# A change to a kernel

A Trainium2 kernel in raw Bass. Each change is traced through the code before it is run; then its result is given, and at the end why.

## The inputs

From the reference program:

~~~python
D_MODEL = 1024
BATCH = 1
SEQ = 1024
DEPTH = 2
DEC_BATCH = 8
DEC_SEQ = 8
PAST_LEN = 8192
PAGE_SIZE = 128
N_MIXERS = 2
N_RET_LAYERS = (DEPTH + 1) // 2
N_SSM_LAYERS = DEPTH // 2
RET_HEADS = 4
RET_DK = D_MODEL // RET_HEADS
RET_DV = 2 * RET_DK
RET_VW = RET_HEADS * RET_DV
RET_IN = 2 * RET_HEADS * RET_DK + 2 * RET_VW
SSM_DINNER = 2 * D_MODEL
SSM_HEADDIM = 64
SSM_HEADS = SSM_DINNER // SSM_HEADDIM
SSM_GROUPS = 8
SSM_DSTATE = 128
SSM_CONV = 4
SSM_CONVDIM = SSM_DINNER + 2 * SSM_GROUPS * SSM_DSTATE
SSM_IN = 2 * SSM_DINNER + 2 * SSM_GROUPS * SSM_DSTATE + SSM_HEADS
CHUNK = 128
ROPE_BASE = 10000.0
EPS = 1e-6
kernel_name = "retnet_mamba2_interleaved_decode_step"
_drawn_inputs = setup_inputs
def setup_inputs(seed: int = 0) -> dict:
    key = jax.random.key(seed)
    ks = jax.random.split(key, 24)
    nr, ns = N_RET_LAYERS, N_SSM_LAYERS
    f32 = jnp.float32
    dt0 = jnp.exp(jax.random.uniform(ks[17], (ns, SSM_HEADS), f32) * (math.log(0.1) - math.log(0.001)) + math.log(0.001))
    return {
        "x_prompt": jax.random.normal(ks[0], (BATCH, SEQ, D_MODEL), f32),
        "x_sample": jax.random.normal(ks[1], (DEC_BATCH, DEC_SEQ, D_MODEL), f32),
        "state_ret": 0.1 * jax.random.normal(ks[2], (nr, DEC_BATCH, RET_HEADS, RET_DK, RET_DV), f32),
        "state_ssm": 0.1 * jax.random.normal(ks[3], (ns, DEC_BATCH, SSM_HEADS, SSM_DSTATE, SSM_HEADDIM), f32),
        "state_conv": jax.random.normal(ks[4], (ns, DEC_BATCH, SSM_CONV - 1, SSM_CONVDIM), f32),
        "ret_norm": 1.0 + 0.02 * jax.random.normal(ks[5], (nr, D_MODEL), f32),
        "ret_w_in": jax.random.normal(ks[6], (nr, D_MODEL, RET_IN), f32) * D_MODEL ** -0.5,
        "ret_head_norm": 1.0 + 0.02 * jax.random.normal(ks[7], (nr, RET_VW), f32),
        "ret_w_out": jax.random.normal(ks[8], (nr, RET_VW, D_MODEL), f32) * RET_VW ** -0.5,
        "ssm_norm": 1.0 + 0.02 * jax.random.normal(ks[9], (ns, D_MODEL), f32),
        "ssm_w_in": jax.random.normal(ks[10], (ns, D_MODEL, SSM_IN), f32) * D_MODEL ** -0.5,
        "ssm_conv_w": jax.random.normal(ks[11], (ns, SSM_CONV, SSM_CONVDIM), f32) * SSM_CONV ** -0.5,
        "ssm_conv_b": 0.01 * jax.random.normal(ks[12], (ns, SSM_CONVDIM), f32),
        "ssm_dt_bias": dt0 + jnp.log(-jnp.expm1(-dt0)),
        "ssm_a_log": jnp.log(jax.random.uniform(ks[13], (ns, SSM_HEADS), f32, 1.0, 16.0)),
        "ssm_d": 1.0 + 0.02 * jax.random.normal(ks[14], (ns, SSM_HEADS), f32),
        "ssm_gate_norm": 1.0 + 0.02 * jax.random.normal(ks[15], (ns, SSM_DINNER), f32),
        "ssm_w_out": jax.random.normal(ks[16], (ns, SSM_DINNER, D_MODEL), f32) * SSM_DINNER ** -0.5,
        "final_norm": 1.0 + 0.02 * jax.random.normal(ks[18], (D_MODEL,), f32),
    }
def setup_inputs(seed=0):
    import zlib
    import numpy as np
    out = dict(_drawn_inputs(seed))
    spreads = {}
    factors = {'ret_head_norm': 3.385,
     'ssm_conv_b': 3.686,
     'ssm_d': 7.986,
     'ssm_gate_norm': 4.233,
     'final_norm': 2.895}
    for name, (base, spread) in spreads.items():
        noise = np.random.default_rng([zlib.crc32(name.encode()), seed]).standard_normal(out[name].shape)
        drawn = base * np.exp(spread * noise) if base else spread * noise
        out[name] = __import__('jax').numpy.asarray(drawn.astype(out[name].dtype))
    for name, factor in factors.items():
        out[name] = (out[name] * factor).astype(out[name].dtype)
    return out
~~~

## The kernel

This version passes the check below. Parts that the changes do not touch are left out, as marked.

~~~python
import numpy as np
import concourse.bass as bass
from concourse import mybir
from contextlib import ExitStack
F32 = mybir.dt.float32
F32R = mybir.dt.float32r
ALU = mybir.AluOpType
ACT = mybir.ActivationFunctionType
P = 128
D = 1024
SEQ = 1024
DB, DS = 8, 8
NS = DB * DS
T = SEQ + NS
KD = D // P
# ... lines 16 to 19 left out
RH, RDK, RDV = 4, 256, 512
RIN = 2 * RH * RDK + 2 * RH * RDV
INNER = 2 * D
KI = INNER // P
SG, SHG, SDS, SHD = 8, 4, 128, 64
SHEADS = SG * SHG
# ... lines 26 to 78 left out
def phase_heads(nc, sb, ps, sem, A, out):
    PAIRS, KH, HT = RIN // P // 2, KD // 2, T // 2
    HB = HT // 2
    TILES = [(h, P * j, min(P, HT - P * j)) for h in range(2) for j in range((HT + P - 1) // P)]
    NT, NH = len(TILES), len(TILES) // 2
    XB, TP = 4, 3
# ... lines 85 to 87 left out
    B11, T2, B21, T3, T1, T4, B22 = range(7)
    SPLIT = (B11, B21, B22, T3, T1, T2, T4)
    ADDED = {T1: 1, T3: 2, T2: 3, T4: 4}
# ... lines 91 to 94 left out
    with ExitStack() as ctx:
        xh = sb(ctx, "x1hi", [P, 7, KH, HT], F32R)
        with ExitStack() as c:
            xr = sb(c, "x1raw", [P, 7, KH, HT], F32)
        xl = sb(ctx, "x1lo", [P, 7, KH, HT], F32R)
        raw = sb(ctx, "w1raw", [P, 2, KD, P], F32)
# ... lines 101 to 105 left out
        ms, eps = sb(ctx, "x1ms", [P, NT], F32), sb(ctx, "x1eps", [P, 1], F32)
        wh, wl, wr, C = [], [], [], []
        for s in range(2):
            if s == 1:
                with ExitStack() as c:
                    xin = sb(c, "x1in", [P, XB, D], F32)
                    gB = sb(c, "x1gain", [P, D], F32)
                    rawA = sb(c, "x1first", [P, 2, KH, HT], F32)
            wh.append(sb(ctx, f"w1hi{s}", [P, 7, KH, P], F32R))
            with ExitStack() as c:
                wr.append(sb(c, f"w1sum{s}", [P, 7, KH, P], F32))
            wl.append(sb(ctx, f"w1lo{s}", [P, 7, KH, P], F32R))
# ... lines 118 to 122 left out
        x_in = [sem(f"x1_in{t}") for t in range(NT)]
        (ident_in, gain_in, eps_in, squared, log, root, normed, turned, x_raw, x_hi, x22, s1_raw, s3_raw, s2_raw, s4_raw, s_hi,
         xa, xs1, xs3, xs2, xs4, s4_hi) = (sem("x1_" + n) for n in (
             "ident_in", "gain_in", "eps_in", "squared", "log", "root", "normed", "turned", "raw", "hi", "22", "s1_raw", "s3_raw",
             "s2_raw", "s4_raw", "s_hi", "a", "s1", "s3", "s2", "s4", "s4_hi"))
        raw_in, raw_done, added, w_high, w_low, tables_in = (
            sem("w1_" + n) for n in ("raw_in", "raw_done", "added", "high", "low", "tables_in"))
        mm, s1_done, c11, u2_done, u3_done, u4_done, c22, c21, c12, crossed, roped, tanhed, gated = (
            sem("y1_" + n) for n in ("mm", "s1", "c11", "u2", "u3", "u4", "c22", "c21", "c12", "crossed", "roped", "tanhed", "gated"))
# ... lines 132 to 134 left out
        def by_k(t):
            w = TILES[t][2]
            return turn_ps[t % TP][:, 0:KD * w].rearrange("p (a k t) -> p a k t", a=2, k=KH)
# ... lines 138 to 143 left out
        def over_pairs(eng, pair):
            for v in range(PAIRS // 2):
                u = 2 * v
                kind, prev = kinds[u], kinds[u - 1] if v else None
                if v == 0 or v == PAIRS // 2 - 1 or kind != prev:
                    for s in range(2):
                        pair(v, s, kind, prev if s == 0 else kind, u + s == 0, u + s == PAIRS - 1)
                elif kinds[u - 2] != kind or v == 1 or kinds[u - 3] != kind:
                    end = next(e for e in range(v, PAIRS // 2) if e == PAIRS // 2 - 1 or kinds[2 * e] != kind)
                    with eng.Fori(v, end) as w:
                        for s in range(2):
                            pair(w, s, kind, kind, False, False)
        with nc.Block() as block:
            @block.sync
            def _(sp):
                def load_x(t):
                    h, at, w = TILES[t]
                    a, b = h * HT + at, h * HT + at + w
                    if t >= XB:
                        sp.wait_ge(turned, t - XB + 1)
                    if a < SEQ:
                        sp.dma_start(xin[0:min(b, SEQ) - a, t % XB, :], A["x_prompt"][0, a:min(b, SEQ), :]).then_inc(x_in[t], 16)
                    if b > SEQ:
                        n = max(a, SEQ)
                        sp.dma_start(xin[n - a:b - a, t % XB, :], sample[n - SEQ:b - SEQ, :]).then_inc(x_in[t], 16)
                def load_raw(u):
                    for j in range(2):
                        sp.dma_start(raw[:, j, :, :], w_v[:, :, bass.ds((2 * u + j) * P, P)]).then_inc(raw_in, 16)
                def store(u, v, s, kind):
                    for j in range(2):
                        if kind == "copy":
                            sp.wait_ge(c12 if j else c11, u + 1)
                            sp.wait_ge(c22 if j else c21, u + 1)
                        if kind == "rope":
                            sp.wait_ge(roped, 2 * u + 2)
                        if kind == "gate":
                            sp.wait_ge(gated, 4 * u - 4 * kinds.index("gate") + 3 + j)
                        sp.dma_start(out[bass.ds((2 * u + j) * P, P), :], C[s][:, j, :]).then_inc(stored[s], 16)
                def pair(v, s, kind, prev, first, last):
                    u = 2 * v + s
                    if not first:
                        store(u - 1, v - 1 + s, 1 - s, prev)
                    if not isinstance(v, int) or u + 2 < PAIRS:
                        sp.wait_ge(raw_done, u + 2)
                        load_raw(u + 2)
# ... lines 189 to 191 left out
                for t in range(1, XB):
                    load_x(t)
                load_raw(0)
                for t in range(XB, NT):
# ... lines 196 to 198 left out
                sp.wait_ge(squared, NT)
                sp.dma_start(cos[:, :], A["cos"]).then_inc(tables_in, 16)
                sp.dma_start(sin[:, :], A["sin"]).then_inc(tables_in, 16)
                over_pairs(sp, pair)
# ... lines 203 to 206 left out
            def _(pe):
                def part(s, idx, i, at):
                    for k in range(KH):
                        for j, (w, x) in enumerate(((wh, xh), (wh, xl), (wl, xh))):
                            last = nc.tensor.matmul(bank[:, 2 * at + i, 0:HB], w[s][:, idx, k, :],
                                                    x[:, idx, k, i * HB:(i + 1) * HB],
                                                    start=(k == 0 and j == 0), stop=(k == KH - 1 and j == 2))
                    if i == 1:
                        last.then_inc(mm, 1)
                def weights(u, idx):
                    pe.wait_ge(w_low, 7 * u + SPLIT.index(idx) + 1)
                def turn(t):
                    w = TILES[t][2]
                    if t >= TP:
                        pe.wait_ge(*((x_hi, t - TP + 1) if t - TP < NH else (x22, t - TP - NH + 1)))
                    pe.wait_ge(normed, t + 1)
                    for k in range(KD):
                        last = nc.tensor.transpose(turn_ps[t % TP][:, k * w:(k + 1) * w], xin[0:w, t % XB, k * P:(k + 1) * P],
                                                   ident[0:w, 0:w])
                    last.then_inc(turned, 1)
                def first_pair():
                    operand = {A11: xa, A12: xa, A22: x22, S1: xs1, S2: xs2, S3: xs3, S4: xs4}
                    def product(idx, i):
                        weights(0, idx)
                        pe.wait_ge(operand[idx], NH if i else HB // P + 1)
# ... lines 232 to 246 left out
                    for t in range(NT):
# ... lines 248 to 253 left out
                def pair(v, s, kind, prev, first, last):
                    u = 2 * v + s
                    if first:
                        first_pair()
                        return
                    for idx in ORDER:
                        weights(u, idx)
                        if idx == A11:
                            pe.wait_ge(c22, u)
                            pe.wait_ge(u4_done, u)
                        if idx == S2:
                            pe.wait_ge(c12 if isinstance(v, int) and v == 0 else c21, u)
                        if idx == A12:
                            pe.wait_ge(c12, u)
                        if idx == S3:
                            pe.wait_ge(c21 if isinstance(v, int) and v == 0 else u3_done, u)
                        if idx == S1:
                            pe.wait_ge(s1_done, u + 1)
                        if idx == A22:
                            pe.wait_ge(u2_done, u + 1)
                        if idx == S4:
                            pe.wait_ge(c11, u + 1)
                        for i in range(2):
                            part(s, idx, i, SLOT[idx])
                over_pairs(pe, pair)
            @block.scalar
            def _(act):
                def high(u, s, idxs):
                    for idx in idxs:
                        if idx in ADDED:
                            act.wait_ge(added, 4 * u + ADDED[idx])
                            src = wr[s][:, idx, :, :]
                        else:
                            act.wait_ge(raw_in, 32 * u + 32)
                            src = raw[:, 1 if idx == B22 else 0, slice(0, KH) if idx == B11 else slice(KH, KD), :]
                        nc.scalar.activation(wh[s][:, idx, :, :], src, ACT.Copy).then_inc(w_high, 1)
                def split_next(u, s):
                    high(u, s, SPLIT)
                def roots(t):
# ... lines 293 to 295 left out
                    nc.scalar.activation(junk[0:w, 0:D], xin[0:w, t % XB, :], ACT.Square, accum_out=m).then_inc(squared, 1)
# ... lines 297 to 300 left out
                def take(t):
                    act.wait_ge(turned, t + 1)
                    if TILES[t][0] == 0:
                        nc.scalar.activation(rawA[:, :, :, offs(t)], by_k(t), ACT.Copy).then_inc(x_raw, 1)
                        nc.scalar.activation(xh[:, A11:A12 + 1:A12 - A11, :, offs(t)], by_k(t), ACT.Copy).then_inc(x_hi, 1)
                    else:
                        nc.scalar.activation(xh[:, A22, :, offs(t)], by_k(t)[:, 1, :, :], ACT.Copy).then_inc(x_hi, 1)
                def high_sums(t):
                    n = t - NH + 1
                    for idx, there in ((S3, s3_raw), (S2, s2_raw), (S1, s1_raw)):
                        act.wait_ge(there, n)
                        nc.scalar.activation(xh[:, idx, :, offs(t)], xr[:, idx, :, offs(t)], ACT.Copy).then_inc(s_hi, 1)
                    act.wait_ge(s4_raw, n)
                    nc.scalar.activation(xh[:, S4, :, offs(t)], xr[:, S4, :, offs(t)], ACT.Copy).then_inc(s4_hi, 1)
                def save_first(u):
                    act.wait_ge(mm, 7 * u + 1)
                    nc.scalar.activation(s1, slot(0), ACT.Copy).then_inc(s1_done, 1)
                def tanh(u, s, n, tile, half, there):
                    Q = 4 * u - 4 * kinds.index("gate") + n
                    act.wait_ge(there, u + 1)
                    if not isinstance(u, int) or Q > 1:
                        act.wait_ge(gated, Q - 1)
                    nc.scalar.activation(prod[:, n % 2, :], half_of(C[s][:, tile, :], half), ACT.Tanh, scale=0.5).then_inc(tanhed, 1)
                def pair(v, s, kind, prev, first, last):
                    u = 2 * v + s
                    if not first:
                        act.wait_ge(u2_done, u)
                        act.wait_ge(c11, u)
                        save_first(u)
                    if prev == "gate":
                        tanh(u - 1, 1 - s, 3, 1, 0, c12)
                    if not last:
                        if first:
                            act.wait_ge(turned, NT)
                        else:
                            act.wait_ge(mm, 7 * u)
                        split_next(u + 1, 1 - s)
                    if kind == "gate":
                        tanh(u, s, 0, 0, 0, c11)
                        tanh(u, s, 1, 1, 1, c22)
                        tanh(u, s, 2, 0, 1, c21)
                nc.scalar.preload_act_table_set("natural_log_exp_and_others")
                act.wait_ge(eps_in, 1)
                for t in range(NT + 2):
                    if t < NT:
                        roots(t)
                    if 1 <= t <= NT:
                        take(t - 1)
                    if t == XB:
                        split_next(0, 0)
                    if t == NH + 4:
                        save_first(0)
                    if t >= NH + 2:
                        high_sums(t - 2)
                over_pairs(act, pair)
# ... lines 356 to 361 stand in the diff
                    pool.wait_ge(s2_raw, n)
                    nc.gpsimd.tensor_tensor(xr[:, S4, :, offs(t)], rawA[:, 1, :, offs(t - NH)], xr[:, S2, :, offs(t)],
                                            ALU.subtract).then_inc(s4_raw, 1)
# ... lines 365 to 382 stand in the diff
                        if idx == T1:
                            dve.wait_ge(added, 4 * u + 3)
                        if idx == T2:
                            dve.wait_ge(added, 4 * u + 4)
# ... lines 387 to 394 stand in the diff
                    dve.wait_ge(root, t + 1)
                    nc.vector.scalar_tensor_tensor(xin[0:w, t % XB, :], xin[0:w, t % XB, :], ms[0:w, t:t + 1], gB[0:w, :],
                                                   ALU.mult, ALU.mult).then_inc(normed, 1)
                def first_half(t):
                    dve.wait_ge(x_hi, t + 1)
                    nc.vector.tensor_tensor(xl[:, A11:A12 + 1:A12 - A11, :, offs(t)], rawA[:, :, :, offs(t)],
                                            xh[:, A11:A12 + 1:A12 - A11, :, offs(t)], ALU.subtract).then_inc(xa, 1)
                def second_half(t):
                    n, first = t - NH + 1, rawA[:, 0, :, offs(t - NH)]
                    a21, a22 = by_k(t)[:, 0, :, :], by_k(t)[:, 1, :, :]
                    dve.wait_ge(turned, t + 1)
                    dve.wait_ge(x_hi, t + 1)
                    nc.vector.tensor_tensor(xr[:, S3, :, offs(t)], first, a21, ALU.subtract).then_inc(s3_raw, 1)
                    nc.vector.tensor_tensor(xl[:, A22, :, offs(t)], a22, xh[:, A22, :, offs(t)], ALU.subtract)
                    dve.wait_ge(s3_raw, n)
                    nc.vector.tensor_tensor(xr[:, S2, :, offs(t)], a22, xr[:, S3, :, offs(t)], ALU.subtract).then_inc(s2_raw, 1)
                    dve.wait_ge(s2_raw, n)
                    dve.sem_inc(x22, 1)
                    nc.vector.tensor_tensor(xr[:, S1, :, offs(t)], xr[:, S2, :, offs(t)], first, ALU.add).then_inc(s1_raw, 1)
                def low_sums(t):
                    n = t - NH + 1
                    for i, (idx, done) in enumerate(((S3, xs3), (S2, xs2), (S1, xs1))):
                        dve.wait_ge(s_hi, 3 * n - 2 + i)
                        if idx == S3:
                            dve.wait_ge(s2_raw, n)
                        if idx == S2:
                            dve.wait_ge(s1_raw, n)
                            dve.wait_ge(s4_raw, n)
                        nc.vector.tensor_tensor(xl[:, idx, :, offs(t)], xr[:, idx, :, offs(t)], xh[:, idx, :, offs(t)],
                                                ALU.subtract).then_inc(done, 1)
                def ready(u, at, v=None, s=None):
                    dve.wait_ge(mm, 7 * u + at)
                    if v is not None and (not isinstance(v, int) or v):
                        dve.wait_ge(stored[s], 32 * v)
                def take_u2(u, at=2):
                    ready(u, at)
                    dve.wait_ge(s1_done, u + 1)
                    if not isinstance(u, int) or u:
                        dve.wait_ge(c12, u)
                    nc.vector.tensor_tensor(u2, slot(1), s1, ALU.add).then_inc(u2_done, 1)
                def take_c11(u, v, s, at=3):
                    ready(u, at, v, s)
                    dve.wait_ge(s1_done, u + 1)
                    nc.vector.tensor_tensor(quarter(s, 0, 0), slot(2), s1, ALU.add).then_inc(c11, 1)
                def take_u3(u, at=4, place=3):
                    ready(u, at)
                    dve.wait_ge(u2_done, u + 1)
                    if not isinstance(u, int) or u:
                        dve.wait_ge(c21, u)
                    nc.vector.tensor_tensor(u3, slot(place), u2, ALU.add).then_inc(u3_done, 1)
                def take_u4(u):
                    ready(u, 5)
                    dve.wait_ge(u3_done, u + 1)
                    nc.vector.tensor_tensor(u2, slot(0), u2, ALU.add).then_inc(u4_done, 1)
                def take_c22(u, s):
                    ready(u, 5)
                    dve.wait_ge(u3_done, u + 1)
                    nc.vector.tensor_tensor(quarter(s, 1, 1), slot(0), u3, ALU.add).then_inc(c22, 1)
                def take_c21(u, s, at=6, place=1):
                    ready(u, at)
                    nc.vector.tensor_tensor(quarter(s, 0, 1), slot(place), u3, ALU.add).then_inc(c21, 1)
                def take_c12(u, s, place=2):
                    ready(u, 7)
                    dve.wait_ge(u4_done, u + 1)
                    nc.vector.tensor_tensor(quarter(s, 1, 0), slot(place), u2, ALU.add).then_inc(c12, 1)
                def rope(u, s, half):
                    n = 2 * u + (0 if half else 1)
                    if not isinstance(u, int) or n:
                        dve.wait_ge(roped, n)
                    a, b = half_of(C[s][:, 0, :], half), half_of(C[s][:, 1, :], half)
                    c, d = half_of(cos, half), half_of(sin, half)
                    dve.wait_ge(c21 if half else c11, u + 1)
                    dve.wait_ge(c22 if half else c12, u + 1)
                    nc.vector.tensor_tensor(prod[:, 0, :], a, c, ALU.mult)
                    nc.vector.tensor_tensor(prod[:, 1, :], a, d, ALU.mult).then_inc(crossed, 1)
                    dve.wait_ge(crossed, 3 * n + 1)
                    nc.vector.tensor_tensor(a, b, d, ALU.mult).then_inc(crossed, 1)
                    dve.wait_ge(crossed, 3 * n + 2)
                    nc.vector.tensor_tensor(b, b, c, ALU.mult).then_inc(crossed, 1)
                    dve.wait_ge(crossed, 3 * n + 3)
                    nc.vector.tensor_tensor(a, prod[:, 0, :], a, ALU.subtract)
                    nc.vector.tensor_tensor(b, prod[:, 1, :], b, ALU.add).then_inc(roped, 1)
                def gate(u, s, n, tile, half):
                    dve.wait_ge(tanhed, 4 * u - 4 * kinds.index("gate") + n + 1)
                    x = half_of(C[s][:, tile, :], half)
                    nc.vector.scalar_tensor_tensor(x, prod[:, n % 2, :], 1.0, x, ALU.add, ALU.mult).then_inc(gated, 1)
                def finish_last(u, s, kind, place=2):
                    take_c12(u, s, place)
                    if kind == "rope":
                        rope(u, s, 0)
                    if kind == "gate":
                        gate(u, s, 3, 1, 0)
# ... lines 487 to 493 stand in the diff
                    take_c22(0, 0)
                    take_u4(0)
                    take_c21(0, 0, 3, 3)
                    low(1, 1, SPLIT[3:7])
                    dma_wait(dve, tables_in, 2)
                    dve.wait_ge(s4_raw, NT - NH)
                    rope(0, 0, 1)
                def pair(v, s, kind, prev, first, last):
                    u = 2 * v + s
                    if first:
# ... lines 504 to 511 stand in the diff
                    take_c11(u, v, s)
                    if not last:
                        low(u + 1, 1 - s, SPLIT[3:5])
                    take_u3(u)
                    if not last:
                        low(u + 1, 1 - s, SPLIT[5:7])
                    if kind == "gate":
                        gate(u, s, 0, 0, 0)
                    take_c22(u, s)
                    take_u4(u)
                    if kind == "gate":
                        gate(u, s, 1, 1, 1)
                    take_c21(u, s)
                    if kind == "rope":
                        rope(u, s, 1)
                    if kind == "gate":
                        gate(u, s, 2, 0, 1)
                nc.vector.memset(eps[:, :], EPS).then_inc(eps_in, 1)
                dma_wait(dve, gain_in, 1)
# ... lines 531 to 538 stand in the diff
                        else:
                            second_half(t - 1)
                    if t == XB:
                        low(0, 0, SPLIT)
                    if t >= NH + 2:
                        low_sums(t - 2)
                over_pairs(dve, pair)
                finish_last(PAIRS - 1, 1, "gate")
def phase_retention(nc, sb, ps, sem, A, O, proj, g_dram, ss_dram, weights, stale):
    NV = RDV // P
    NK = RDK // P
    with ExitStack() as ctx:
        SL = 4
        qk = sb(ctx, "r_qk", [P, SL, 2 * NK, P], F32)
        vg = sb(ctx, "r_vg", [P, SL, 2 * NV, P], F32)
        qs, gs = sb(ctx, "r_qs", [P, NK, NS], F32), sb(ctx, "r_gs", [P, NV, NS], F32)
        kks, vvs = sb(ctx, "r_kks", [P, NK, 2, NS], F32), sb(ctx, "r_vvs", [P, NV, 2, NS], F32)
        S = sb(ctx, "r_S", [P, NK, RDV], F32)
        s_in = sb(ctx, "r_sin", [P, 2, NK, RDV], F32)
        s_out = sb(ctx, "r_sout", [P, NK, RDV], F32)
        kt = sb(ctx, "r_kt", [P, 2, RDK], F32)
        v = sb(ctx, "r_v", [P, 2, RDV], F32)
        kts = sb(ctx, "r_kts", [P, RDK], F32R)
        ktm = sb(ctx, "r_ktm", [P, 2, RDK], F32R)
        vs_ktf = sb(ctx, "r_vs_ktf", [P, RDV], F32)
        vs, ktf = vs_ktf[0:NS, :], vs_ktf[NS:P, 0:RDK]
        vhi, vlo = sb(ctx, "r_vhi", [P, RDV], F32R), sb(ctx, "r_vlo", [P, RDV], F32R)
        qd = sb(ctx, "r_qd", [P, 2, NK, P], F32)
        qm = sb(ctx, "r_qm", [P, NK, DB * NS], F32)
        sc = sb(ctx, "r_sc", [P, 2, P], F32)
        scs = sb(ctx, "r_scs", [NS, NS], F32)
        crs = sb(ctx, "r_crs", [NS, RDV], F32)
        sq = sb(ctx, "r_sq", [P, NV, P], F32)
        gn = sb(ctx, "r_gn", [P, 3, NV, P], F32)
        ssr = sb(ctx, "r_ssr", [1, 3, P], F32)
        rdec = sb(ctx, "r_dec", [P, RH, P + NS], F32)
        rq = sb(ctx, "r_rq", [P, RH, P], F32)
        rcol = sb(ctx, "r_col", [P, RH, 5], F32)
        seqcol = sb(ctx, "r_seqcol", [P, DB], F32)
        ident = sb(ctx, "r_ident", [P, P], F32)
        ones = sb(ctx, "r_ones", [P, P], F32)
        misc = ps(ctx, "r_misc", [P, BANK])
        v_ps = ps(ctx, "r_vps", [P, BANK])
        y_ps = ps(ctx, "r_y", [P, NV, P])
        cr_ps = ps(ctx, "r_cr", [P, RDV])
        st_ps = ps(ctx, "r_st", [P, NK, RDV])
        sb_ps = ps(ctx, "r_sb", [P, NK, RDV])
        k_ps, sc_ps, ss_ps = misc[:, 0:RDK], misc[:, RDK:RDK + P], misc[:, RDK + P:RDK + 2 * P]
        names = ("in0", "in1", "in2", "in3", "ins", "sin0", "sin1", "stored", "S_stored",
                 "k_t", "v_t", "sc_mm", "k_ev", "v_ev", "sc_ev", "q_dec", "q_own", "y_mm", "sq", "sq_half", "sq_sum",
                 "gated", "ss_mm", "g_out0", "g_out1", "g_out2", "ss_out0", "ss_out1", "ss_out2",
                 "ss_ev", "st_mm", "st_add", "sb_mm", "sb_add", "k_own", "halves", "cr_ev")
# ... lines 591 to 607 left out
        with nc.Block() as block:
# ... lines 609 to 683 left out
            def _(pe):
# ... lines 685 to 708 left out
                def squares(n, r, turned, scored):
                    pe.wait_ge(q["k_ev"], turned + B)
# ... lines 711 to 732 left out
                def group(h, first=False, more=True):
                    for c in range(NCH):
# ... lines 735 to 749 left out
                        if c or not first:
                            turned = prep(h1, c1) + 1 if following else 9 * RH
                            squares(n - 1, P if c else NS, turned, turned - 1 if following else turned)
# ... lines 753 to 782 left out
                    turned = prep(h + 1, 0) + 1 if more else 9 * RH
                    squares(n - 1, P, turned, turned)
# ... lines 785 to 917 left out
            def _(dve):
# ... lines 919 to 933 left out
                def group(h, first=False, more=True):
                    for c in range(NCH):
# ... lines 936 to 953 left out
                        if c == 0:
# ... lines 955 to 957 left out
                            nc.vector.tensor_tensor(vlo[0:NS, :], vs[:, :], vhi[0:NS, :], ALU.subtract).then_inc(q["halves"], 1)
                            nc.vector.tensor_tensor(kts[NS:P, :], ktf, kts[NS:P, :],
                                                    ALU.subtract).then_inc(q["halves"], 1)
# ... lines 961 to 974 left out
def phase_ssd(nc, sb, ps, sem, A, O, room, xn_dram, params, rows_dram, dtail, lnb, etot, etot_s, g_dram, ss_dram, weights, stale):
# ... lines 976 to 980 left out
    H, NT = SHEADS, NCH + 1
# ... lines 982 to 985 left out
    with ExitStack() as ctx:
        SL = 4
        DH = 2
        hi, lo, raw, whi, wlo, mid, th, zb_even = room
# ... lines 990 to 999 left out
        with ExitStack() as temps:
            crows = sb(temps, "d_crows", [CROWS, CONVDIM], F32)
            draw = sb(temps, "d_raw", [P, KD, H], F32)
            dhi, dlo = sb(temps, "d_whi", [P, KD, H], F32R), sb(temps, "d_wlo", [P, KD, H], F32R)
            dbias, alog, nega = (sb(temps, "d_" + x, [H, 1], F32) for x in ("bias", "alog", "nega"))
            y, e = sb(temps, "d_y", [H, T], F32), sb(temps, "d_e", [H, T], F32)
            la, cum, dt_tok = (sb(temps, "d_" + x, [P, NT, H], F32) for x in ("la", "cum", "dt_tok"))
# ... lines 1007 to 1035 left out
        xraw = [zb[1].rearrange("p j t -> p (j t)")[:, b * KD * TB:(b + 1) * KD * TB] if b < BLK - 1 else
                zb[0][:, ZS:NT6, :].rearrange("p j t -> p (j t)")[:, 0:KD * TB] for b in range(BLK)]
        xraw = [x.rearrange("p (k t) -> p k t", k=KD) for x in xraw]
        x_in = [sem(f"d_x_in{b}") for b in range(BLK)]
        x_high, x_low, c_in, c_turned, c_taken, d_loaded, d_high, d_low, mm, step, clamped, tr, trd, sums, rows_out = (
            sem("d_" + x) for x in ("x_high", "x_low", "c_in", "c_turned", "c_taken", "loaded", "high", "low", "mm", "step",
                                    "clamped", "tr", "trd", "sums", "rows_out"))
        names = ("in0", "in1", "in2", "in3", "ins", "sin0", "sin1", "stored0", "stored1", "S_stored", "turned", "tok", "vt",
# ... lines 1044 to 1086 left out
        with nc.Block() as block:
            @block.sync
            def _(sp):
                def load_weights(G, j):
                    held(sp, q["w_lo"], NT6 * G + j - 1 + B, passed)
                    sp.dma_start(raw[:, j % 2, :, :], w_v[:, :, bass.ds(w_col(G, j), P)]).then_inc(q[f"raw{j % 2}"], 16)
# ... lines 1093 to 1145 left out
                def load_raw(j):
                    sp.dma_start(raw[:, j, :, :], w_v[:, :, w_col(0, j):w_col(0, j) + P]).then_inc(q[f"raw{j}"], 16)
# ... lines 1148 to 1202 left out
            def _(pe):
                for n in names:
                    pe.sem_inc(q[n], B)
                def unit(G, S, order=None):
# ... lines 1207 to 1212 left out
                    for k in range(KD):
                        if order is not None and j == 0 and k % (KD // 2) == 0:
                            pe.wait_ge(x_low, 2 * b + k // (KD // 2) + 1)
                        for i, (wt, x) in enumerate(passes):
                            last = nc.tensor.matmul(pr_ps[:, n % 2, 0:TB], wt[:, j % 2, k, :], x[:, k, b * TB:(b + 1) * TB],
                                                    start=(k == 0 and i == 0), stop=(k == KD - 1 and i == 2))
                    last.then_inc(q["p_mm"], 1)
                def turn(g, c, par):
# ... lines 1221 to 1225 left out
                    last.then_inc(q["turned"], 1)
# ... lines 1227 to 1311 left out
                def step_products():
# ... lines 1313 to 1315 left out
                    for k in range(KD):
                        for i, (wt, x) in enumerate(passes):
                            for b in range(BLK):
                                last = nc.tensor.matmul(dt_ps[0:H, b, 0:TB], wt[:, k, :], x[:, k, b * TB:(b + 1) * TB],
                                                        start=(k == 0 and i == 0), stop=(k == KD - 1 and i == 2))
                    last.then_inc(mm, 1)
                def steps_by_tokens(i):
                    pe.wait_ge(trd, i + 1)
                    for c in range(NT):
# ... lines 1325 to 1327 left out
                def running_sums():
                    pe.wait_ge(trd, 5)
                    nc.tensor.matmul(c_ps[:, 0:NCH * H], upto[:, :], la[:, 0:NCH, :], start=True, stop=True)
                    nc.tensor.matmul(c_ps[0:NS, NCH * H:NT * H], upto_s[:, :], la[0:NS, NCH, :], start=True, stop=True)
# ... lines 1332 to 1380 left out
            def _(act):
                def weights_high(G, j):
                    held(act, q[f"raw{j % 2}"], 16 * (NT6 // 2 * G + j // 2 + 1) + B, passed)
                    held(act, q["p_mm"], NU * G + BLK * (j - 1) + B, passed)
                    nc.scalar.activation(whi[:, j % 2, :, :], raw[:, j % 2, :, :], ACT.Copy).then_inc(q["w_hi"], 1)
# ... lines 1386 to 1433 left out
                def by_tokens(g, c):
                    n, r = prep(g, c), width(c)
                    held(act, q["turned"], n + 1 + B, passed)
# ... lines 1437 to 1533 left out
                def block_high(b):
                    dma_wait(act, x_in[b], 1)
                    for i in range(2):
                        ks = slice(i * KD // 2, (i + 1) * KD // 2)
# ... lines 1538 to 1549 left out
                def softplus(i):
                    if i == 0:
                        act.wait_ge(mm, 1)
# ... lines 1553 to 1731 left out
            def _(dve):
                def weights_low(G, j):
                    held(dve, q["w_hi"], NT6 * G + j + 1 + B, passed)
                    nc.vector.tensor_tensor(wlo[:, j % 2, :, :], raw[:, j % 2, :, :], whi[:, j % 2, :, :],
                                            ALU.subtract).then_inc(q["w_lo"], 1)
# ... lines 1737 to 1851 left out
                def block_low(b):
                    for i in range(2):
                        dve.wait_ge(x_high, 2 * b + i + 1)
                        v = (slice(None), slice(i * KD // 2, (i + 1) * KD // 2))
                        at = v + (slice(b * TB, (b + 1) * TB),)
                        nc.vector.tensor_tensor(lo[at], xraw[b][v], hi[at], ALU.subtract).then_inc(x_low, 1)
                def step_weights():
                    dve.wait_ge(d_high, 1)
                    nc.vector.tensor_tensor(dlo[:, :, :], draw[:, :, :], dhi[:, :, :], ALU.subtract).then_inc(d_low, 1)
# ... lines 1861 to 1865 left out
                def steps_by_tokens():
                    for i, dst in enumerate((dt_tok, la)):
                        dve.wait_ge(tr, i + 1)
                        src = tk[:, i, 0:NT * H].rearrange("p (c h) -> p c h", h=H)
# ... lines 1870 to 1874 left out
                def running_sums():
                    dve.wait_ge(sums, 1)
                    nc.vector.tensor_copy(cum[:, 0:NCH, :], c_ps[:, 0:NCH * H].rearrange("p (c h) -> p c h", h=H))
                    nc.vector.tensor_copy(cum[0:NS, NCH, :], c_ps[0:NS, NCH * H:NT * H]).then_inc(trd, 1)
# ... lines 1879 to 1881 left out
                    nc.vector.tensor_tensor(dtail[:, 0:NCH, :], tot_ps[:, 0:NCH * H].rearrange("p (c h) -> p c h", h=H),
                                            cum[:, 0:NCH, :], ALU.subtract)
                    dve.wait_ge(trd, 7)
                    nc.vector.tensor_tensor(dtail[0:NS, NCH, :], c_ps[0:NS, 320:320 + H], cum[0:NS, NCH, :],
                                            ALU.subtract).then_inc(trd, 1)
# ... lines 1887 to 1891 left out
                def step_factors():
# ... lines 1893 to 1896 left out
                    nc.vector.tensor_tensor(lnb[:, 0:NCH, :], lnb[:, 0:NCH, :], cum[:, 0:NCH, :], ALU.subtract)
                    nc.vector.tensor_tensor(lnb[0:NS, NCH, :], lnb[0:NS, NCH, :], cum[0:NS, NCH, :],
                                            ALU.subtract).then_inc(trd, 1)
# ... lines 1900 to 1935 left out
def split_weights(nc, sem, tag, w, gain, hn, raw, whi, wlo):
    w_in = [sem(f"{tag}w_in{k}") for k in range(KI)]
    hn_in, high_done, low_done = sem(tag + "hn_in"), sem(tag + "w_high"), sem(tag + "w_low")
    def load_gain(eng):
        eng.dma_start(hn[:, :], gain.rearrange("(k p) -> p k", p=P), allow_slow_non_contiguous=True).then_inc(hn_in, 16)
    def load(eng, k):
        eng.dma_start(raw[:, k, :], w[k * P:(k + 1) * P, :]).then_inc(w_in[k], 16)
    def high(act, k):
# ... lines 1944 to 1946 left out
        nc.scalar.activation(whi[:, k, :], raw[:, k, :], ACT.Copy, scale=hn[:, k:k + 1]).then_inc(high_done, 1)
    def low(dve, k):
# ... lines 1949 to 1951 left out
        nc.vector.scalar_tensor_tensor(wlo[:, k, :], raw[:, k, :], hn[:, k:k + 1], whi[:, k, :],
                                       ALU.mult, ALU.subtract).then_inc(low_done, 1)
# ... lines 1954 to 1956 left out
def phase_mix(nc, sb, ps, sem, tag, A, whi, wlo, NG, scale, g_dram, ss_dram, resid, gain, stale, h_dram=None,
              turned_dram=None, y=None):
    NT, PARTS, KP = NCH + 1, 4, KI // 4
    per = KI // NG
    rows = [P if t < NCH else NS for t in range(NT)]
    halves = [slice(i * BANK, (i + 1) * BANK) for i in range(D // BANK)]
    g_v = g_dram.rearrange("(k p) t -> p k t", p=P)
    with ExitStack() as ctx:
# ... lines 1965 to 1969 left out
        xT = sb(ctx, tag + "xT", [P, 2, KD, P], F32) if turned_dram is not None else None
# ... lines 1971 to 1973 left out
        ms = sb(ctx, tag + "ms", [P, NT], F32)
        acc = ps(ctx, tag + "acc", [P, 2, D])
        pt = ps(ctx, tag + "pt", [P, 2, KD * P])
        g_in = [[sem(f"{tag}g_in{s}{i}") for i in range(PARTS)] for s in range(2)]
        ss_in, res_in, h_out, x_out = ([sem(f"{tag}{n}{s}") for s in range(2)] for n in ("ss_in", "res_in", "h_out", "x_out"))
        consts, ready, g_log, g_root, scaled, hi_done, lo_done, mm, added, squared, log, root, normed, turned, xT_done = (
            sem(tag + n) for n in ("consts", "ready", "g_log", "g_root", "scaled", "hi_done", "lo_done", "mm", "added",
                                   "squared", "log", "root", "normed", "turned", "xT_done"))
# ... lines 1982 to 1987 left out
        with nc.Block() as block:
            @block.sync
            def _(sp):
# ... lines 1991 to 2006 left out
                def store(t):
                    if h_dram is not None:
                        sp.wait_ge(added, t + 1)
# ... lines 2010 to 2027 left out
                for t in range(NT):
                    if t + 2 < NT:
# ... lines 2030 to 2033 left out
                    if t + 2 < NT:
                        load_resid(t + 2)
                for s in range(2):
                    n = len(range(s, NT, 2))
# ... lines 2038 to 2041 left out
            def _(pe):
# ... lines 2043 to 2049 left out
                def turn(t):
# ... lines 2051 to 2056 left out
                    for k in range(KD):
                        last = nc.tensor.transpose(pt[:, t % 2, k * r:(k + 1) * r], xn[0:r, t % 2, k * P:(k + 1) * P],
                                                   ident[0:r, 0:r])
                    last.then_inc(turned, 1)
                for t in range(NT):
                    if t >= 2:
                        pe.wait_ge(added, t - 1)
                    for i in range(PARTS):
# ... lines 2065 to 2067 left out
                        if i == PARTS - 1:
                            last.then_inc(mm, 1)
                        if turned_dram is not None and t and i == 2:
                            turn(t - 1)
                if turned_dram is not None:
                    turn(NT - 1)
            @block.scalar
            def _(act):
# ... lines 2076 to 2083 left out
                def high(t, i):
                    act.wait_ge(scaled, part(t, i))
                    if t >= 2 and i == 0:
                        act.wait_ge(mm, t - 1)
# ... lines 2088 to 2094 left out
                for t in range(NT):
                    r = rows[t]
                    if t + 2 < NT:
                        group_roots(t + 2)
                    act.wait_ge(added, t + 1)
                    if t >= 2:
                        if y is not None:
                            dma_wait(act, x_out[t % 2], t // 2)
                        else:
                            act.wait_ge(turned, t - 1)
# ... lines 2105 to 2111 left out
                    if t + 2 < NT:
                        for i in range(PARTS):
                            high(t + 2, i)
                    if turned_dram is not None:
                        act.wait_ge(turned, t + 1)
                        if t >= 2:
                            dma_wait(act, x_out[t % 2], t // 2)
                        nc.scalar.activation(xT[:, t % 2, :, 0:r], pt[:, t % 2, 0:KD * r].rearrange("p (k r) -> p k r", k=KD),
                                             ACT.Copy).then_inc(xT_done, 1)
            @block.vector
            def _(dve):
# ... lines 2123 to 2129 left out
                def low(t, i):
                    dve.wait_ge(hi_done, part(t, i))
                    v = (slice(None), t % 2, ks(i), slice(0, rows[t]))
                    nc.vector.tensor_tensor(glo[v], gr[v], ghi[v], ALU.subtract).then_inc(lo_done, 1)
# ... lines 2134 to 2140 left out
                for t in range(NT):
                    r = rows[t]
                    dve.wait_ge(mm, t + 1)
                    dma_wait(dve, res_in[t % 2], t // 2 + 1)
                    nc.vector.tensor_tensor(h[0:r, t % 2, :], h[0:r, t % 2, :], acc[0:r, t % 2, :], ALU.add).then_inc(added, 1)
                    if t + 2 < NT:
# ... lines 2147 to 2151 left out
                    if t + 2 < NT:
# ... lines 2153 to 2161 left out
def program(nc, A, O):
    with ExitStack() as top:
# ... lines 2164 to 2178 left out
        def scratch(name, shape):
            return nc.dram_tensor(name, shape, F32, kind="Internal").ap()
# ... lines 2181 to 2187 left out
        with ExitStack() as c:
            whi = sb(c, "w2hi", [P, KI, D], F32R)
            with ExitStack() as c1:
                raw = sb(c1, "w2raw", [P, KI, D], F32)
# ... lines 2192 to 2194 left out
            weights = split_weights(nc, sem, "w2", A["ret_w_out"][0, :, :], A["ret_head_norm"][0, :], hn, raw, whi, wlo)
# ... lines 2196 to 2202 left out
        with ExitStack() as keep:
# ... lines 2204 to 2209 left out
            with ExitStack() as c:
                hi, lo = sb(c, "xn2hi", [P, KD, T], F32R), sb(c, "xn2lo", [P, KD, T], F32R)
                zw = (2 + 2 * (SHG * SHD // P)) * CINW
                shared = (hi, lo, sb(c, "p3raw", [P, 2, KD, P], F32), sb(c, "p3whi", [P, 2, KD, P], F32R),
                          sb(c, "p3wlo", [P, 2, KD, P], F32R), sb(c, "p3mid", [P, 2, CINW], F32), sb(c, "p3th", [P, CINW], F32),
                          sb(c, "p3zb0", [P, zw // CINW, CINW], F32))
            with ExitStack() as c:
                whi = sb(c, "w4hi", [P, KI, D], F32R)
                with ExitStack() as c1:
                    raw = sb(c1, "w4raw", [P, KI, D], F32)
                wlo = sb(c, "w4lo", [P, KI, D], F32R)
                before = finished()
                weights = split_weights(nc, sem, "w4", A["ssm_w_out"][0, :, :], A["ssm_gate_norm"][0, :], hn, raw, whi, wlo)
                with ExitStack() as c1:
                    sb(c1, "room_rest", [P, 2 * KD * T + 6 * KD * P + 3 * CINW + zw - 2 * KI * D], F32)
# ... lines 2225 to 2229 left out
def kernel(**inputs):
# ... lines 2231 to 2234 left out
    A = {n: nc.dram_tensor(f"in_{n}", arrays[f"in_{n}"].shape, F32, kind="ExternalInput").ap() for n in _INS}
    for n, a in shape_constants().items():
        arrays[f"const_{n}"] = a
        A[n] = nc.dram_tensor(f"const_{n}", a.shape, F32, kind="ExternalInput").ap()
    O = {n: nc.dram_tensor(f"out_{n}", s, F32, kind="ExternalOutput").ap() for n, s in _OUTS}
# ... lines 2240 to 2242 left out
~~~

## The check

Each version is built for the chip and then run in the instruction-level simulator with its race detector on. The run must end, and the outputs must be finite and agree with the reference within bounds. A version can fail by a data race, a semaphore race, a deadlock, NaN or inf, wrong values, a read of memory that it has not written, or a refusal by the build. The simulator fills memory that was never written with NaN and refuses most reads of bytes that still belong to an earlier tile.

## Change 1, to the kernel above

~~~diff
--- before.py
+++ after.py
@@ -356,6 +356,27 @@
                 tanh(PAIRS - 1, 1, 3, 1, 0, c12)
             @block.gpsimd
             def _(pool):
+                def add_weights(u, s):
+                    pool.wait_ge(raw_in, 32 * u + 32)
+                    b11, b21, b12, b22 = raw[:, 0, 0:KH, :], raw[:, 0, KH:KD, :], raw[:, 1, 0:KH, :], raw[:, 1, KH:KD, :]
+                    t1, t2, t3, t4 = (wr[s][:, idx, :, :] for idx in (T1, T2, T3, T4))
+                    nc.gpsimd.tensor_tensor(t1, b12, b11, ALU.subtract).then_inc(added, 1)
+                    nc.gpsimd.tensor_tensor(t3, b22, b12, ALU.subtract).then_inc(added, 1)
+                    pool.wait_ge(added, 4 * u + 1)
+                    nc.gpsimd.tensor_tensor(t2, b22, t1, ALU.subtract).then_inc(added, 1)
+                    pool.wait_ge(added, 4 * u + 3)
+                    nc.gpsimd.tensor_tensor(t4, b21, t2, ALU.subtract).then_inc(added, 1)
+                def pair(v, s, kind, prev, first, last):
+                    u = 2 * v + s
+                    if last:
+                        return
+                    if first:
+                        pool.wait_ge(turned, NT)
+                        pool.wait_ge(s1_raw, NT - NH)
+                    else:
+                        pool.wait_ge(mm, 7 * u)
+                    add_weights(u + 1, 1 - s)
+                add_weights(0, 0)
                 pool.wait_ge(x_raw, NH)
                 for t in range(NH, NT):
                     n = t - NH + 1
@@ -365,18 +386,9 @@
                     pool.wait_ge(s4_hi, n)
                     nc.gpsimd.tensor_tensor(xl[:, S4, :, offs(t)], xr[:, S4, :, offs(t)], xh[:, S4, :, offs(t)],
                                             ALU.subtract).then_inc(xs4, 1)
+                over_pairs(pool, pair)
             @block.vector
             def _(dve):
-                def add_weights(u, s):
-                    dve.wait_ge(raw_in, 32 * u + 32)
-                    b11, b21, b12, b22 = raw[:, 0, 0:KH, :], raw[:, 0, KH:KD, :], raw[:, 1, 0:KH, :], raw[:, 1, KH:KD, :]
-                    t1, t2, t3, t4 = (wr[s][:, idx, :, :] for idx in (T1, T2, T3, T4))
-                    nc.vector.tensor_tensor(t1, b12, b11, ALU.subtract).then_inc(added, 1)
-                    nc.vector.tensor_tensor(t3, b22, b12, ALU.subtract).then_inc(added, 1)
-                    dve.wait_ge(added, 4 * u + 1)
-                    nc.vector.tensor_tensor(t2, b22, t1, ALU.subtract).then_inc(added, 1)
-                    dve.wait_ge(added, 4 * u + 3)
-                    nc.vector.tensor_tensor(t4, b21, t2, ALU.subtract).then_inc(added, 1)
                 def low(u, s, idxs):
                     for idx in idxs:
                         dve.wait_ge(w_high, 7 * u + SPLIT.index(idx) + 1)
@@ -387,8 +399,7 @@
                         src = wr[s][:, idx, :, :] if idx in ADDED else \
                             raw[:, 1 if idx == B22 else 0, slice(0, KH) if idx == B11 else slice(KH, KD), :]
                         nc.vector.tensor_tensor(wl[s][:, idx, :, :], src, wh[s][:, idx, :, :], ALU.subtract).then_inc(w_low, 1)
-                        if idx == B22:
-                            dve.wait_ge(w_low, 7 * u + SPLIT.index(idx) + 1)
+                        if idx == T4:
                             dve.sem_inc(raw_done, 1)
                 def norm(t):
                     w = TILES[t][2]
@@ -487,7 +498,6 @@
                 def first_pair():
                     dve.wait_ge(turned, NT)
                     take_c11(0, 0, 0, 2)
-                    add_weights(1, 1)
                     take_u2(0, 4)
                     low(1, 1, SPLIT[0:3])
                     take_u3(0, 6, 2)
@@ -504,8 +514,6 @@
                         first_pair()
                         return
                     finish_last(u - 1, 1 - s, prev, 1 if isinstance(v, int) and v == 0 else 2)
-                    if not last:
-                        add_weights(u + 1, 1 - s)
                     take_u2(u)
                     if not last:
                         low(u + 1, 1 - s, SPLIT[0:3])
@@ -531,8 +539,6 @@
                 for t in range(NT + 2):
                     if t < NT:
                         norm(t)
-                    if t == XB:
-                        add_weights(0, 0)
                     if 1 <= t <= NT:
                         if t - 1 < NH:
                             first_half(t - 1)
~~~

### Trace

1. The diff, in order.
- Hunk 1 defines `add_weights` and `pair` under `block.gpsimd`. They read `raw` and write `wr[s]` at T1..T4, increment `added`, and wait on `raw_in`, `turned`, `s1_raw` and `mm`. `add_weights(0, 0)` comes first.
- Hunk 2 adds `over_pairs(pool, pair)` after the S4 loop and removes the vector `add_weights`.
- Hunk 3, in `low`, drops the wait on `w_low` and moves `sem_inc(raw_done, 1)` from B22 to T4.
- Hunks 4, 5 and 6 remove the vector calls for u = 1, for u + 1, and for 0 at `t == XB`.

2. Operand legality. The adds are F32 `tensor_tensor` from SBUF to SBUF on the Pool engine, with PSUM absent, and the S4 subtract already has that form. Each core handles its own partitions, so the cross-core hazard in the Trainium skill (GPSIMD Engine Reference) does not arise: t2 reads t1 in the same partitions, after `added >= 4u+1`.

3. Counts of `added`. For u = 0: t1 gives 1, t3 gives 2, then `wait added >= 1`, t2 gives 3, `wait >= 3`, t4 gives 4. ADDED maps T1:1, T3:2, T2:3, T4:4, which matches. Only Pool increments `added`, so for u = 1 the values are 5..8 and for u = 15 they are 61..64. The counts agree.

4. Does Pool overwrite live memory? `wr[s]` is released before `wl[s]` is allocated at equal size, so both occupy the same bytes. Writing T1..T4 of pair u+1 into side 1-s destroys the low parts of pair u-1. `pool.wait_ge(mm, 7 * u)` means seven products of each pair 0..u-1 are finished, so PE has stopped reading. In-place overwriting by `low` on T1 needs t2's read finished (`added >= 4u+3`), and T2 needs t4's (`4u+4`); both waits remain. Closed.

5. First use of side 1. `wh[1]` and `wr[1]` lie over `xin`, `gB` and `rawA`. HT = 544, so there are 5 tiles a half, NT = 10, NH = 5. Offsets: `xin` 0..16384, `gB` 16384..20480, `rawA` 20480..37888; `wh[1]` 0..14336, `wr[1]` 14336..28672. `turned >= 10` covers the readers of `xin` and, through `normed`, of `gB`. `s1_raw >= 5` covers the last vector reads of `rawA[:, 0]`. Pool's own S4 read of `rawA` is finished because its loop waited `s4_hi`, which follows `s4_raw`. The S4 loop also ends before `over_pairs`. Ordered.

6. Vector's `low(1, 1, ...)` writes B22 at 26624..28672, inside `rawA[:, 0]`. The removed vector `add_weights(1, 1)` carried waits on `raw_in` and `added`. The earlier vector read by S1 is covered by `dve.wait_ge(s1_raw, n)` in `low_sums`. B11 high waits `raw_in`, and low waits `w_high`, so the raw data has landed. Nothing is lost there.

7. Can a cycle form? Pool's first add needs only `raw_in >= 32`. Act's `split_next(0, 0)` waits `added` up to 4 and vector's `low` waits `w_high` up to 7, giving `raw_done` = 1. For u = 1, Pool needs `turned` 10 and `s1_raw` 5, both produced before `over_pairs`. In a middle trip u = 6, Pool needs `mm >= 42` (pair 5 finished), PE on pair 6 needs only `w_low` up to 49, and `raw_done` 8 comes from `low(7, ..., T4)`, which needs `mm >= 46`. SP then loads `raw(8)`. At u = 15 `last` returns. No cycle is found.

8. The release of `raw`. Its readers for pair n are four Pool adds, three Act highs (B11, B21, B22) and three vector lows. SPLIT is B11, B21, B22, T3, T1, T2, T4. At T4 vector waits `w_high >= 7n+7`. Act's T4 high waited `added >= 4n+4`, so every Pool read is complete, and Act's B highs precede its T4 high. Those two engines are closed.

9. Do the vector reads finish before `dve.sem_inc(raw_done, 1)`? Before the change, `dve.wait_ge(w_low, 7u+3)` stood directly ahead of it. Afterwards the increment follows T4's issue with no wait on a vector completion. The Trainium skill (PSUM, Engine vs sequencer instructions) says that the sequencer waits only for earlier instructions to be dispatched, so a standalone increment is not a completion signal.

10. Could some other wait cover B22's low?
- For n = 1, yes: `take_u3(0)` follows `low(1, 1, SPLIT[0:3])`, and `take_c22` waits `u3_done >= 1` before T4's low.
- For n = 0, `low(0, 0, SPLIT)` issues all seven together; the place of `load_raw(1)` among SP's waits is in the lines left out.
- For n = u+1 in a steady pair, the order is low B11, B21, B22; `take_c11(u)`; low T3, T1; `take_u3(u)`; low T2, T4; `sem_inc`.

11. Waits in that stretch for u = 6, n = 7: `mm >= 45`, `s1_done >= 7`, `stored`, `w_high` 53 to 56, `added >= 31` and 32, `mm >= 46`, `u2_done >= 7`, `c21 >= 6`. `u2` of pair 6 was issued before the lows. `mm` 46 is the fourth product; `c11 >= 7` guards S4, whose slot 2 is first emptied by c11 after the third product and then read by `take_c12` at the seventh, so it cannot gate the fourth. `w_high` and `added` of pair 7 depend on Act and Pool, which waited only `mm >= 42`, `raw_in` and each other. None shows a vector completion after B22's low.

12. On the writer's side, SP for u = 6 does `store(5)`, whose waits concern pair 5 results, then `raw_done >= 8`, then `load_raw(8)` writes `raw[:, 0..1]`. Vector's reads of `raw` for B11, B21 and B22 of pair 7 have no completion edge to that DMA.

13. Is distance in the queue enough? The four later lows plus two takes make a late read unlikely in time. Yet the skill grants no completion from dispatch, and this code guards distant same-engine hazards by semaphore: `low_sums` waits `s2_raw`, and the old vector version waited `added` at T1. The removed `w_low` wait served precisely this edge.

14. Weighing. Pool's adds, counts, reused bytes and progress all close. The remaining fault is in hunk 3: `raw_done` no longer implies that vector's reads of `raw` are complete, so the next weight DMA into `raw` is unordered with them. A race detector going by ordering edges should report it; values would probably be right in timing. The forecast is a data race on `raw`.

Verdict before the run: it fails with a data race (chance of passing: 23 in 100).

### Result

The version failed with a data race.

~~~text
RaceCondition: Single-core race (core 0)
WRITE(w1raw) without proper synchronization with prior op READ(w1raw) which is DVE instruction #86, but this WRITE is only synchronized with DVE instructions through #85. The current op is SDMA packets on HWDGE queue of SP (qSPDynamicHW) engines 0,1,2,3,4,5,6,7,8,9,10,11,12,13,14,15 (#23 on engine 0).
Prior Instruction I-4320 : DVE TensorTensor wait:S[w1_high]>=15 out=[dt.float32r@w1lo0_set:[[3584, 128], [1, 512]]] in=[dt.float32@w1raw_set:[[2048, 128], [1, 512]], dt.float32r@w1hi0_set:[[3584, 128], [1, 512]]] op=AluOpType.subtract  update:S[w1_low]++1
Current Instruction I-87 :  SP DMACopy wait:S[w1_raw_done]>=3 out=[dt.float32@w1raw_set:[[2048, 128], [128, 8], [1, 128]]] in=[dt.float32@in_ret_w_in_set+768:[[6144, 128], [786432, 8], [1, 128]]] queue=qSPDynamicHW mode=Copy oob_is_err=True cce_op=AluOpType.bypass single_packet=False ant_dge_precooked=True  update:S[w1_raw_in]+=16
~~~

## Trying a fix

Steps 9 to 12 found this. DVE #86, waiting `w1_high` >= 15, is B11's low for weights 2; SP's DMA, waiting `w1_raw_done` >= 3, is `load_raw(3)`. The standalone increment needs a `w_low` completion wait after T4, covering all three vector reads of `raw`.

~~~diff
--- before.py
+++ after.py
@@ -401,4 +401,5 @@
                         nc.vector.tensor_tensor(wl[s][:, idx, :, :], src, wh[s][:, idx, :, :], ALU.subtract).then_inc(w_low, 1)
                         if idx == T4:
+                            dve.wait_ge(w_low, 7 * u + SPLIT.index(idx) + 1)
                             dve.sem_inc(raw_done, 1)
                 def norm(t):
~~~

At T4 the wait asks for 7u + 7, the total of all seven lows, so B11, B21 and B22 have finished reading `raw`. T4's low also follows every Act and Pool read through `w_high` and `added`. All seven counted increments are already issued, so no cycle is added. A fault hidden behind the first remains possible in the left-out lines or in the reuse of `wr`, but the printed counts agree, so a pass is likely. Chance of passing: 88 in 100.

The patched version passed the check.

The run confirms that the wait closes the reported edge with Pool's adds kept; it was not run on a chip. The patch cures the fault. T4's low reads `wr`, not `raw`, and the wait asks for more than the fault needs. Vector's last read of `raw` is B22's low, four lows earlier, and Pool's last is the t4 add, which `dve.wait_ge(added, 4 * u + 4)` shows complete before T2's low. A wait at the same place for `w_low` >= 7u + 3, the count that the removed wait asked for, would close the same edge; it was not run. Given up is the dispatch of vector's next instruction while T4's low runs. No other printed place needs mending, and no hunk was tested alone.

## Why change 1 failed

The rule comes from the PSUM page of the Trainium skill: a standalone increment follows dispatch, not completion. Before the change, `dve.wait_ge(w_low, 7 * u + SPLIT.index(idx) + 1)` stood after B22's low and asked for 7u + 3. Only vector increments `w_low`, and its queue is strict FIFO, so that count covered the three B lows. A chip is exposed too: the DMA can overwrite `raw` while a low is still queued or reading.

The trace in hindsight. Steps 9 to 12 decided it, reaching the reported edge through pair 7. Step 7 has two false statements. "At u = 15 `last` returns": RIN is 6144, so PAIRS = 6144 // 128 // 2 = 24 and `last` is u = 23. "PE on pair 6 needs only `w_low` up to 49": `pair` on PE also waits on `c22`, `u4_done`, `c12`, `c21`, `u3_done`, `s1_done`, `u2_done` and `c11`. Neither touches the finding, and the patched version ran to its end. Step 10's doubt about `load_raw(1)` rests on left-out lines; the failing run reported no race on the loads before `load_raw(3)`. Step 11 leaned on the left-out ORDER and SLOT. Its statement that Act and Pool "waited only `mm >= 42`, `raw_in` and each other" is false for Act: before `split_next(7, 1)` its `pair` also waits `u2_done >= 6`, `c11 >= 6` and, in `save_first(6)`, `mm >= 43`. The two vector completions named there are of pair 5 and precede the pair 7 lows, so the finding stands.

To carry over. When a standalone release such as `dve.sem_inc(raw_done, 1)` is moved or loses the wait in front of it, check that a wait ahead of it, direct or through another engine, proves the last read of the released buffer complete, or put the increment on that read or on a drain; later instructions merely issued in between do not supply that proof.
